# A change to a kernel

A Trainium2 kernel in raw Bass. Each change is traced through the code before it is run; then its result is given, and at the end why.

## The inputs

From the reference program:

~~~python
D_MODEL = 2048
BATCH = 1
SEQ = 256
DEPTH = 2
DEC_BATCH = 8
DEC_SEQ = 8
PAST_LEN = 2048
PAGE_SIZE = 128
N_MIXERS = 2
N_RET_LAYERS = (DEPTH + 1) // 2
N_CONV_LAYERS = DEPTH // 2
N_META = 16
RET_HEADS = 8
RET_DK = D_MODEL // RET_HEADS
RET_DV = 2 * RET_DK
RET_QK = RET_HEADS * RET_DK
RET_V = RET_HEADS * RET_DV
CHUNK = 128
CONV_WIDTH = 3
CONV_E = D_MODEL
ROPE_BASE = 10000.0
LN_EPS = 1e-5
GN_EPS = 1e-6
DEEPNORM_ALPHA = (2.0 * DEPTH) ** 0.25
DEEPNORM_BETA = (8.0 * DEPTH) ** -0.25
kernel_name = "retnet_shortconv_hybrid_step"
_drawn_inputs = setup_inputs
def setup_inputs(seed: int = 0) -> dict:
    key = jax.random.key(seed)
    ks = jax.random.split(key, 13)
    f32 = jnp.float32
    x_prompt = jax.random.normal(ks[0], (BATCH, SEQ, D_MODEL), f32)
    x_sample = jax.random.normal(ks[1], (DEC_BATCH, DEC_SEQ, D_MODEL), f32)
    gam = 1.0 - np.exp2(-5.0 - np.arange(RET_HEADS, dtype=np.float32))
    s_scale = jnp.asarray((1.0 / (1.0 - gam)) ** 0.5, f32)[None, None, :, None, None]
    state_ret = jax.random.normal(ks[2], (N_RET_LAYERS, DEC_BATCH, RET_HEADS, RET_DK, RET_DV), f32) * s_scale
    state_conv = jax.random.normal(ks[3], (N_CONV_LAYERS, DEC_BATCH, CONV_WIDTH - 1, CONV_E), f32)
    meta = jax.random.normal(ks[4], (N_META, D_MODEL), f32)
    w_ret_in = jax.random.normal(ks[5], (N_RET_LAYERS, D_MODEL, 2 * RET_QK + 2 * RET_V), f32) * D_MODEL ** -0.5
    w_ret_out = (jax.random.normal(ks[6], (N_RET_LAYERS, RET_V, D_MODEL), f32)
                 * (2.0 / (RET_V + D_MODEL)) ** 0.5 * DEEPNORM_BETA)
    w_conv_in = jax.random.normal(ks[7], (N_CONV_LAYERS, D_MODEL, 4 * CONV_E), f32) * D_MODEL ** -0.5
    conv_w = jax.random.normal(ks[8], (N_CONV_LAYERS, CONV_WIDTH, CONV_E), f32) * CONV_WIDTH ** -0.5
    w_conv_out = (jax.random.normal(ks[9], (N_CONV_LAYERS, CONV_E, D_MODEL), f32)
                  * (2.0 / (CONV_E + D_MODEL)) ** 0.5 * DEEPNORM_BETA)
    ln_g = 1.0 + 0.02 * jax.random.normal(ks[10], (DEPTH, D_MODEL), f32)
    ln_b = 0.02 * jax.random.normal(ks[11], (DEPTH, D_MODEL), f32)
    return {"x_prompt": x_prompt, "x_sample": x_sample, "state_ret": state_ret, "state_conv": state_conv,
            "meta": meta, "w_ret_in": w_ret_in, "w_ret_out": w_ret_out, "w_conv_in": w_conv_in,
            "conv_w": conv_w, "w_conv_out": w_conv_out, "ln_g": ln_g, "ln_b": ln_b}
def setup_inputs(seed=0):
    import zlib
    import numpy as np
    out = dict(_drawn_inputs(seed))
    spreads = {}
    factors = {}
    for name, (base, spread) in spreads.items():
        noise = np.random.default_rng([zlib.crc32(name.encode()), seed]).standard_normal(out[name].shape)
        drawn = base * np.exp(spread * noise) if base else spread * noise
        out[name] = __import__('jax').numpy.asarray(drawn.astype(out[name].dtype))
    for name, factor in factors.items():
        out[name] = (out[name] * factor).astype(out[name].dtype)
    return out
~~~

## The kernel

This version passes the check below. Parts that the changes do not touch are left out, as marked.

~~~python
import math
from contextlib import ExitStack
import numpy as np
import concourse.bass as bass
from concourse import mybir
F32 = mybir.dt.float32
F32R = mybir.dt.float32r
ALU = mybir.AluOpType
ACT = mybir.ActivationFunctionType
P = 128
D = 2048
KT = D // P
SEQ, META, NB, DSEQ, PAST = 256, 16, 8, 8, 2048
NSAMP = NB * DSEQ
PROMPT = META + SEQ
# ... lines 16 to 18 left out
N = T - CUT
NOUT = N - (WIDTH - 1)
NP_ = PROMPT - CUT
HEADS, DK, DV = 8, 256, 512
DKB, DVB = DK // P, DV // P
# ... lines 24 to 35 left out
CPH = 32
RAW = 4
SPL = 2
NE = KT
CPE = 8
HEAD_CH = HEADS * CPH
# ... lines 42 to 56 stand in the diff
KV_CONV = {(2, 0): 0, (2, 5): 1, (3, 2): 2, (3, 7): 3}
KU_CONV = {(2, 1): 0, (2, 2): 1, (2, 3): 2, (2, 4): 3, (2, 6): 4, (2, 7): 5, (3, 0): 6, (3, 1): 7,
           (3, 3): 8, (3, 4): 9, (3, 5): 10, (3, 6): 11, (4, 0): 12, (4, 1): 13, (4, 2): 14, (4, 3): 15}
PLAIN = 5
KS_AT = {17: (0, 1, 2), 18: (3, 4, 5), 19: (6, 7), 20: (8, 9), 21: (10, 11)}
# ... lines 62 to 64 left out
def due(table, i, first=False, last=False):
    own = [(0, table[i])] if i in table and not last else []
    return own + ([(1, table[i + CPH])] if i + CPH in table and not first else [])
class Count:
    def __init__(self, sem, per=1, credit=0):
        self.sem, self.per, self.credit = sem, per, credit
    def at(self, r, j=1, back=0):
        return r * self.per + (j + self.credit - back * self.per)
def hybrid_step(nc, x_t, w_head, w_conv, w_cout, s_in, tables, trig, consts, lnp, cw, cs_in,
                y_t, s_prompt, s_out, cs_out):
    ctx = ExitStack()
    with ctx:
        def sb(name, shape, dt=F32):
            return ctx.enter_context(nc.sbuf_tensor(name, [P] + shape, dt))
        def count(name, per=1, credit=0):
            return Count(ctx.enter_context(nc.semaphore(name)), per, credit)
        xh, xl = sb("x_hi", [KT, T + 2], F32R), sb("x_lo", [KT, T + 2], F32R)
        acc = sb("residual", [KT, T])
# ... lines 83 to 86 left out
        lnt = sb("ln_params", [2, 2, KT])
        bank_p = [ctx.enter_context(nc.psum_tensor(f"proj{i}", [P, 512], F32)) for i in range(2)]
        bank_q = ctx.enter_context(nc.psum_tensor("qs", [P, 512], F32))
        bank_r = [ctx.enter_context(nc.psum_tensor(f"side{i}", [P, 512], F32)) for i in range(5)]
# ... lines 91 to 97 left out
        def rb(name, shape, dt=F32):
            return ret.enter_context(nc.sbuf_tensor(name, [P] + shape, dt))
# ... lines 100 to 120 left out
        z_hi = qkz[:, 0:DVB * N].rearrange("p (d n) -> p d n", d=DVB)
        z_lo = qkz[:, DVB * N:2 * DVB * N].rearrange("p (d n) -> p d n", d=DVB)
# ... lines 123 to 155 left out
        p_dve = count("proj_read_dve", 20, 2)
# ... lines 157 to 186 left out
        n_x, n_sq = norms("centred", TURN), norms("squared", TURN)
        n_qs, n_qp = norms("square_added", TURN, TURN), norms("square_multiplied")
# ... lines 189 to 199 left out
        def sums_read(n, k):
            return (p_dve.sem, p_dve.at(HEADS - 1, 5 + k)) if n == 0 else (o_read.sem, k + 1)
        def square_used(n, k):
            return (n_qs[n].sem, n_qs[n].at(0, k + 1)) if k < SQS[n] else (n_qp[n].sem, k + 1 - SQS[n])
        def blk(k, n=0):
            c = slice(META if n else CUT, T)
            return acc[:, k, c] if isinstance(k, int) else acc[:, bass.ds(k, 1), c].rearrange("p a n -> p (a n)")
        def cols(ap, n):
            return ap[:, 2 * n:N]
        def conv_done(j, i):
            return j * CPE + (HEAD_CH + SPL + i + 1)
# ... lines 211 to 216 stand in the diff
        def _(sp):
            def load_chunk(base, r, per, i, src):
                sp.wait_ge(w_l.sem, r * per + (base + i + 1))
                sp.dma_start(w_raw[:, i % RAW, :], src).then_inc(w_in[i % RAW].sem, 16)
            for c in range(XC):
                cs = slice(c * KT // XC, (c + 1) * KT // XC)
# ... lines 223 to 237 left out
            def head_loads(h, first):
                for i in range(first, CPH):
# ... lines 240 to 244 left out
                    for n in KS_AT.get(i, ()):
                        stack_rows(n, k_hi, k_lo, 0, k_st, k_ps, ks_in, kp_in)
                    for n in VS_AT.get(i, ()):
# ... lines 248 to 258 left out
            with sp.Fori(0, NE) as j:
                for i in range(CPE):
# ... lines 261 to 271 left out
        def _(pool):
# ... lines 273 to 285 left out
            def store(h, b, back=0):
                pool.wait_ge(s_new.sem, s_new.at(h, 8 * (b // 4) + 4 + b % 4 + 1, back))
                pool.sem_inc(passed.sem, 1)
                pool.dma_start(s_out[b, h - back], sb_[:, b % 4, :, :]).then_inc(sb_out[b % 4].sem, 16)
            def reload(h, b, back=0):
                pool.wait_ge(sb_out[b % 4].sem, sb_out[b % 4].at(h, 16 * (b // 4 + 1), back))
# ... lines 292 to 301 left out
            def add_sum(n, k):
# ... lines 303 to 307 left out
                pool.tensor_tensor(dst, src, blk(k, n), ALU.add).then_inc(n_su[n].sem, 1)
            def add_square(n, slot, made, before):
                pool.wait_ge(n_sq[n].sem, made)
                pool.wait_ge(n_qs[n].sem, before)
                s = cols(ln_qs, n)
                pool.tensor_tensor(s, s, cols(ln_x[:, slot], n), ALU.add).then_inc(n_qs[n].sem, 1)
# ... lines 314 to 367 left out
            with pool.Fori(3, OUT_CH // 4 - 1) as j:
                for i in range(TURN):
                    add_square(1, i, n_sq[1].at(j, i - 5, 1), n_qs[1].at(j, i - 6, 1))
                for e in range(2):
# ... lines 372 to 374 left out
                    pool.tensor_tensor(s, s, blk(2 * j + e, 1), ALU.add).then_inc(n_su[1].sem, 1)
# ... lines 376 to 385 left out
        def _(act):
            def round_chunk(base, r, per, i):
                rounds = per // RAW
                first = base // RAW
                act.wait_ge(w_in[i % RAW].sem, r * (16 * rounds) + 16 * (first + i // RAW + 1))
                act.wait_ge(w_hu.sem, r * per + (base + i + 1))
                act.wait_ge(w_l.sem, r * per + (base + i + 1 - SPL + RAW))
                act.copy(w_hi[:, i % SPL, :], w_raw[:, i % RAW, :]).then_inc(w_h.sem, 1)
# ... lines 394 to 402 left out
            def first_mean():
                act.wait_ge(n_first[1].sem, 1)
                act.activation(cols(ln_c, 1), bank_q[:, 2:N], ACT.Copy, scale=float(KT // FIRST)).then_inc(n_c[1].sem, 1)
# ... lines 406 to 409 left out
            def square(n, slot, made):
                act.wait_ge(n_x[n].sem, made)
                x = cols(ln_x[:, slot], n)
                act.activation(x, x, ACT.Square).then_inc(n_sq[n].sem, 1)
            def head(h, first, last=False):
# ... lines 415 to 421 left out
                def z_round(*js):
                    for j in js:
                        act.wait_ge(z_f.sem, z_f.at(h, j + 1))
                        act.copy(z_hi[:, j, :], tmp[:, j % 2, 0:N]).then_inc(z_h.sem, 1)
                def side(i):
# ... lines 427 to 439 left out
                    if 10 <= i <= 16 and i % 2 == 0:
                        g = 4 + (i - 10) // 2
                        act.wait_ge(w_lu.sem, w_lu.at(h, 2 * g + 2))
                        act.copy(v_t[:, g - 4, :], bank_p[g % 2][:, 0:T]).then_inc(p_act.sem, 1)
# ... lines 444 to 456 left out
                    if i == 17:
                        for m in range(3):
                            rows = KEY[m][1]
                            act.wait_ge(vt_done.sem, vt_done.at(h, m + 1))
                            act.copy(v_hi[0:rows, m, :], bank_r[m][0:rows, :]).then_inc(vn_h.sem, 1)
                    if 18 <= i <= 24 and i % 2 == 0:
                        g = 8 + (i - 18) // 2
                        act.wait_ge(w_lu.sem, w_lu.at(h, 2 * g + 2))
                        act.activation(gate[:, g - 8, :], bank_p[g % 2][:, 0:N], ACT.Silu).then_inc(p_act.sem, 1)
# ... lines 466 to 476 left out
                for i in range(CPH):
                    if i > 1 and i - 1 not in EARLY or i == 1 and not first:
                        round_chunk(0, h, CPH, i)
                    if i in EARLY:
                        round_chunk(0, h, CPH, i + 1)
                    side(i)
                    for t in QS_AT.get(i, ()):
                        s_round(t)
                    if last and i == 25:
                        act.wait_ge(ln_in.sem, 16)
                        act.copy(xh[:, :, T:T + 2], lnt[:, :, 0, :].rearrange("p a k -> p k a")).then_inc(gx_h.sem, 1)
                    if last and i >= 26:
                        gained_hi(i - 26)
                round_chunk(0, h, CPH, CPH)
                if last:
# ... lines 492 to 499 left out
            def norm(first):
                act.activation(gate_touch[:, :], gate_touch[:, :], ACT.Sqrt).then_inc(gate_set.sem, 1)
                for k in range(first, KT):
                    square(1, k % TURN, k + 1)
                act.wait_ge(n_mean[1].sem, 1)
                act.copy(cols(ln_m, 1), bank_r[0][:, 2:N]).then_inc(n_m[1].sem, 1)
# ... lines 506 to 517 left out
            def z_gate(j):
                act.wait_ge(c_n.sem, c_n.at(j, 3))
                act.activation(z_sb[:, :], t_z[:, 0:NOUT], ACT.Silu, bias=gb[:, 2, 1:2]).then_inc(c_z.sem, 1)
            def block_bias(j):
                act.wait_ge(n_s[0].sem, n_s[0].at(j))
# ... lines 523 to 536 stand in the diff
                        act.wait_ge(n_mean[0].sem, 1)
                        act.activation(ln_m[:, :], bank_r[0][:, 0:N], ACT.Copy, scale=-1.0).then_inc(n_m[0].sem, 1)
                        gain_bias(0, 0, bank_p[0], N, 2)
                    if i == 4:
                        act.activation(gate_touch[:, :], gate_touch[:, :], ACT.Sqrt).then_inc(gate_set.sem, 1)
                        gain_bias(0, 1, bank_p[1], N, 3)
                    if i == 6:
                        std(0)
                        act.activation(gate_touch[:, :], gate_touch[:, :], ACT.Silu).then_inc(gate_set.sem, 1)
# ... lines 546 to 560 stand in the diff
                    if i == 3:
                        gain_bias(j, 0, bank_p[0], N, 2)
                    if i == 4:
                        gain_bias(j, 1, bank_p[1], N, 3)
                        c_bias(j)
                    if i == 5:
                        block_bias(j)
                    if i == 6:
# ... lines 569 to 574 stand in the diff
            conv(1, conv_first_end)
            for j in range(2, PLAIN):
                conv(j)
            with act.Fori(PLAIN, NE) as j:
# ... lines 579 to 585 stand in the diff
                        for q in range(TURN):
                            square(1, q, n_x[1].at(j, q - 5, 1))
            for j in range(3):
                out_chunks(j)
            with act.Fori(3, OUT_CH // 4 - 1) as j:
# ... lines 591 to 593 left out
            for k in range(KT):
# ... lines 595 to 597 left out
        def _(dve):
            f = lambda ap: ap.bitcast(F32)
            TT = dve.tensor_tensor
            def rest_chunk(base, r, per, i):
                dve.wait_ge(w_h.sem, r * per + (base + i + 1))
                dve.wait_ge(w_lu.sem, r * per + (base + i + 1))
                TT(w_lo[:, i % SPL, :], w_raw[:, i % RAW, :], f(w_hi[:, i % SPL, :]), ALU.subtract).then_inc(w_l.sem, 1)
            dve.sem_inc(w_l.sem, w_l.credit)
            dve.sem_inc(p_dve.sem, p_dve.credit)
# ... lines 607 to 609 left out
            for c in range(XC):
                cs = slice(c * KT // XC, (c + 1) * KT // XC)
                dve.wait_ge(x_h.sem, c + 1)
                TT(xl[:, cs, 0:T], acc[:, cs, :], f(xh[:, cs, 0:T]), ALU.subtract).then_inc(x_l.sem, 1)
# ... lines 614 to 623 left out
            add = ALU.add
            def kv_update(h, t, back):
                g, r = t // 4, t % 4
                f, d = g // 2, g % 2
                if d == 0:
                    dve.wait_ge(sb_in[r].sem, sb_in[r].at(h, 16 * (f + 1), back))
                dve.wait_ge(kv_done.sem, kv_done.at(h, g + 1, back))
                dve.wait_ge(sd_set.sem, sd_set.at(h, 1, back))
                s = sb_[:, r, d, :]
                dve.scalar_tensor_tensor(s, s, sd_h[:, :], bank_r[1 + r][:, :], ALU.mult, add).then_inc(s_new.sem, 1)
            def centre(k, slot, free):
# ... lines 635 to 637 left out
                TT(cols(ln_x[:, slot], 1), blk(k, 1), cols(ln_c, 1), ALU.subtract).then_inc(n_x[1].sem, 1)
            def centre_blocks(ks):
                for k in ks:
                    dve.wait_ge(*sums_read(1, k))
                    centre(k, k % TURN, square_used(1, k - TURN) if k >= TURN else None)
            def centre_first(ks):
                dve.wait_ge(n_first[0].sem, 1)
                dve.wait_ge(ks_in.sem, ks_in.at(HEADS - 1, ks_in.per))
                dve.wait_ge(vs_in.sem, vs_in.at(HEADS - 1, vs_in.per))
                for k in ks:
                    dve.wait_ge(*sums_read(0, k))
                    if k >= SLOTS:
                        dve.wait_ge(*square_used(0, k - SLOTS))
                    dve.scalar_tensor_tensor(ln_x[:, k % SLOTS], bank_q[:, 0:N], -float(KT // FIRST), blk(k), ALU.mult,
                                             add).then_inc(n_x[0].sem, 1)
# ... lines 653 to 657 left out
            def head(h, first, last=False):
                def q_or_k(i, bank, raw, t_sem, rot_sem, c0):
# ... lines 660 to 662 left out
                    if i == 0:
                        TT(raw[:, 0, :], src, cos, ALU.mult)
                        TT(raw[:, 1, :], src, sin, ALU.mult).then_inc(p_dve.sem, 1)
                    else:
                        TT(tmp[:, 0, 0:n], src, sin, ALU.mult).then_inc(t_sem.sem, 1)
                        TT(tmp[:, 1, 0:n], src, cos, ALU.mult).then_inc(p_dve.sem, 1)
                        dve.wait_ge(t_sem.sem, t_sem.at(h))
                        TT(raw[:, 0, :], raw[:, 0, :], tmp[:, 0, 0:n], ALU.subtract).then_inc(rot_sem.sem, 1)
                        dve.wait_ge(p_dve.sem, p_dve.at(h, 2 if raw is q_raw else 4))
                        TT(raw[:, 1, :], raw[:, 1, :], tmp[:, 1, 0:n], add).then_inc(rot_sem.sem, 1)
                def s_rest(t):
# ... lines 674 to 676 left out
                    TT(s_lo[:, t % 2, :], sa[:, b % 2, t % 2, :], f(s_hi[:, t % 2, :]), ALU.subtract).then_inc(s_l.sem, 1)
                def out_read(c):
                    for e in range(2):
                        if e == 0:
                            dve.wait_ge(o_even.sem, o_even.at(h, c + 1))
# ... lines 682 to 688 stand in the diff
                        q_or_k(0, bank_p[0], q_raw, q_t, q_rot, CUT)
                    if i == 4:
                        dve.wait_ge(w_lu.sem, w_lu.at(h, 4))
                        q_or_k(1, bank_p[1], q_raw, q_t, q_rot, CUT)
# ... lines 693 to 696 left out
                        TT(qs, q_raw[:, :, NP_:N], dec, ALU.mult).then_inc(qs_t.sem, 1)
                        dve.wait_ge(q_h.sem, q_h.at(h))
                        TT(q_lo, q_raw, f(q_hi), ALU.subtract).then_inc(q_l.sem, 1)
                        dve.wait_ge(qz_h.sem, qz_h.at(h))
                        qs4 = qs.rearrange("p d (b r) -> p d b r", b=NB)
                        for d in range(DKB):
                            z = TT(qz_rows[:, d, :, 64:72], qs4[:, d], f(qz_rows[:, d, :, 0:8]), ALU.subtract)
                        z.then_inc(qz_l.sem, 1)
                    if i == 6:
                        dve.wait_ge(w_lu.sem, w_lu.at(h, 6))
                        q_or_k(0, bank_p[0], k_raw, k_t, k_rot, 0)
                    if i == 8:
                        dve.wait_ge(w_lu.sem, w_lu.at(h, 8))
                        q_or_k(1, bank_p[1], k_raw, k_t, k_rot, 0)
                        dve.wait_ge(k_h.sem, k_h.at(h))
                        TT(kt_lo, k_raw, f(kt_hi), ALU.subtract).then_inc(k_l.sem, 1)
                    if i == 9:
                        dve.wait_ge(k_rot.sem, k_rot.at(h, 2))
                        dec = tab[:, KD_AT:KD_AT + T].unsqueeze(1).to_broadcast([P, DKB, T])
                        TT(k_dec, k_raw, dec, ALU.mult).then_inc(k_d.sem, 1)
                    if i == 12:
                        for m in range(3):
                            rows = KEY[m][1]
                            src = (bank_r[3][0:rows, 256 * m:256 * m + 256] if m < 2 else bank_r[4][0:rows, 0:256])
                            dve.wait_ge(kn_h.sem, kn_h.at(h, max(m + 1, 2)))
                            o, hi = k_lo[0:rows, m, :], f(k_hi[0:rows, m, :])
                            TT(o, src, hi, ALU.subtract).then_inc(kn_l.sem, 1)
                    if i in (13, 14):
                        ms = ((0, 1), (2,))[i - 13]
                        for m in ms:
                            rows, n, bank = KEY[m][1], SC[m][1], bank_r[(1, 2, 0)[m]]
# ... lines 728 to 730 left out
                            TT(tmp[0:rows, m % 2, 0:n], bank[0:rows, 0:n], tab[0:rows, M_AT[m]:M_AT[m] + n],
                               ALU.mult).then_inc(a_f.sem, 1)
                        for m in ms:
# ... lines 734 to 736 left out
                            TT(a_lo[0:rows, at], tmp[0:rows, m % 2, 0:n], f(a_hi[0:rows, at]), ALU.subtract).then_inc(a_l.sem, 1)
                    if i == 17:
                        for m in range(3):
                            rows = KEY[m][1]
                            dve.wait_ge(vn_h.sem, vn_h.at(h, m + 1))
                            TT(v_lo[0:rows, m, :], bank_r[m][0:rows, :], f(v_hi[0:rows, m, :]), ALU.subtract).then_inc(vn_l.sem, 1)
                    if i == 19:
# ... lines 744 to 746 left out
                        TT(y_f[:, 1, :], bank_q[:, :], f(y_f[:, 0, :]), ALU.subtract).then_inc(yf_l.sem, 1)
                    if i in (19, 20):
                        for t in ((0, 1), (2,))[i - 19]:
                            rows = QRY[t][1]
                            dve.wait_ge(y_done.sem, y_done.at(h, t + 1))
                            dve.bn_stats(stat[0:rows, t, :], bank_r[t][0:rows, :]).then_inc(y_st.sem, 1)
# ... lines 753 to 755 left out
                    if i == 20:
                        dve.wait_ge(y_ag.sem, y_ag.at(h, 3))
                        dve.tensor_scalar(gvar[:, :], mv[:, :, 1], GN_EPS, None, add).then_inc(y_ve.sem, 1)
                    if i == 21:
                        dve.wait_ge(y_rs.sem, y_rs.at(h))
                        for t in range(3):
                            rows = QRY[t][1]
                            dve.tensor_scalar(y_n[0:rows, t, :], bank_r[t][0:rows, :], mv[0:rows, t, 0:1],
                                              rstd[0:rows, t:t + 1], ALU.subtract, ALU.mult).then_inc(y_nm.sem, 1)
                    if i in (23, 24):
                        for j in range(3) if i == 23 else (3,):
                            dve.wait_ge(yt_done.sem, yt_done.at(h, j + 1))
                            dve.wait_ge(p_act.sem, p_act.at(h, 5 + j))
                            if j >= 2:
                                dve.wait_ge(z_l.sem, z_l.at(h, j - 1))
                            TT(tmp[:, j % 2, 0:N], bank_r[j % 3][:, 0:N], gate[:, j, :], ALU.mult).then_inc(z_f.sem, 1)
                            dve.wait_ge(z_h.sem, z_h.at(h, j + 1))
# ... lines 773 to 780 stand in the diff
                        rest_chunk(0, h, CPH, i)
                    else:
                        if i > 1 or i == 1 and not first:
                            rest_chunk(0, h, CPH, i)
# ... lines 785 to 790 stand in the diff
                        TT(xl[:, :, T:T + 2], lnt[:, :, 0, :].rearrange("p a k -> p k a"), f(xh[:, :, T:T + 2]),
# ... lines 792 to 802 stand in the diff
                head(h, False)
            head(HEADS - 1, False, True)
            def mean_step(n):
                v = [cols(ln_v[:, i], n) for i in range(3)]
                dve.wait_ge(n_m[n].sem, 1)
                if n == 0:
                    dve.scalar_tensor_tensor(v[1], bank_q[:, 0:N], float(KT // FIRST), ln_m[:, :], ALU.mult, add).then_inc(n_f[n].sem, 1)
                else:
                    TT(v[1], cols(ln_m, n), cols(ln_c, n), ALU.subtract).then_inc(n_f[n].sem, 1)
                dve.wait_ge(n_f[n].sem, 1)
                TT(v[0], v[1], v[1], ALU.mult).then_inc(n_f[n].sem, 1)
            def variance(n, bank):
                v = [cols(ln_v[:, i], n) for i in range(3)]
                dve.wait_ge(n_f[n].sem, 2)
                dve.wait_ge(n_qp[n].sem, KT - SQS[n])
                dve.scalar_tensor_tensor(v[0], bank[:, 2 * n:N], LN_EPS, v[0], add, ALU.subtract).then_inc(n_f[n].sem, 1)
# ... lines 819 to 821 left out
            def norm():
# ... lines 823 to 825 left out
                def less(ks):
                    for k in ks:
                        TT(blk(k, 1), blk(k, 1), cols(ln_m, 1), ALU.subtract).then_inc(n_t2[1].sem, 1)
                less(range(LESS, LESS + 2))
                over_std(1)
                less(range(LESS + 2, KT))
                dve.wait_ge(n_f[1].sem, 4)
                for k in range(KT):
                    if k < LESS:
                        dve.wait_ge(n_t[1].sem, k + 1)
                    else:
                        dve.wait_ge(n_t2[1].sem, k - LESS + 1)
                    dve.scalar_tensor_tensor(blk(k, 1), blk(k, 1), lnt[:, 0, 1, k:k + 1], cols(ln_r, 1), ALU.mult,
                                             ALU.mult).then_inc(n_s[1].sem, 1)
            def read_proj(j, q, bank, out, n):
                dve.wait_ge(c_g.sem, c_g.at(j, q + 1))
                dve.scalar_tensor_tensor(out, ln_m[:, N - n:N], gb[:, q, 0:1], bank[:, 0:n], ALU.mult, add).then_inc(c_t.sem, 1)
            def scale_proj(j, q, out, n):
                dve.wait_ge(c_t.sem, c_t.at(j, q + 1))
                TT(out, out, ln_r[:, N - n:N], ALU.mult).then_inc(c_n.sem, 1)
            def weights(j, n):
                return cwt[:, j, n:n + 1] if isinstance(j, int) else w_j[:, n:n + 1]
            def block_params(j):
                at = bass.ds(j, 1)
                if not isinstance(j, int):
# ... lines 851 to 853 left out
            def gated_input(j):
# ... lines 855 to 858 left out
                dve.scalar_tensor_tensor(u[:, 0:NP_], t_v[:, 0:NP_], b, c_sb[:, 0:NP_], add, ALU.mult).then_inc(c_v.sem, 1)
                dve.scalar_tensor_tensor(u_s[:, :, 2:], bs(t_v[:, NP_:N]), b, bs(c_sb[:, NP_:N]), add, ALU.mult).then_inc(c_v.sem, 1)
            def taps(j, ns):
                dve.wait_ge(c_v.sem, c_v.at(j, 2))
                dve.wait_ge(c_st.sem, c_st.at(j))
                if not isinstance(j, int):
                    dve.wait_ge(c_w.sem, c_w.at(j) - PLAIN)
                for n in ns:
                    w0 = weights(j, n)
                    for s, (dst, src) in enumerate(((cv[:, 0:SEQ], u[:, n:n + SEQ]), (cv_s, u_s[:, :, n:n + DSEQ]))):
                        if n == 0:
                            dve.tensor_scalar(dst, src, w0, None, ALU.mult).then_inc(c_x.sem, 1)
                        else:
                            dve.wait_ge(c_x.sem, c_x.at(j, 2 * (n - 1) + s + 1))
                            dve.scalar_tensor_tensor(dst, src, w0, dst, ALU.mult, add).then_inc(c_x.sem, 1)
# ... lines 874 to 877 left out
            def block_norm(j, step):
                if step == 0:
                    TT(blk(j), blk(j), ln_m[:, :], add).then_inc(n_t2[0].sem, 1)
# ... lines 881 to 883 left out
            def gated_output(j):
                dve.wait_ge(c_n.sem, c_n.at(j, 4))
                dve.wait_ge(c_z.sem, c_z.at(j))
                dve.scalar_tensor_tensor(b_z[:, :], t_b[:, 0:NOUT], gb[:, 3, 1:2], z_sb[:, :], add, ALU.mult).then_inc(c_b.sem, 1)
                dve.wait_ge(c_b.sem, c_b.at(j))
                dve.wait_ge(c_x.sem, c_x.at(j, 6))
                TT(m_f[:, :], b_z[:, :], cv[:, :], ALU.mult).then_inc(c_m.sem, 1)
            def conv_first():
                for i in range(CPE):
                    if i:
# ... lines 894 to 900 stand in the diff
                        variance(0, bank_r[3])
                        over_std(0)
                rest_chunk(HEAD_CH, 0, CPE, CPE)
                dve.wait_ge(n_f[0].sem, 4)
                read_proj(0, 0, bank_p[0], c_sb[:, :], N)
                read_proj(0, 1, bank_p[1], t_v, N)
# ... lines 907 to 910 left out
            def conv_first_end(i):
# ... lines 912 to 915 left out
                if i == 1:
                    read_proj(0, 2, bank_r[1], t_z[:, 0:NOUT], NOUT)
                    read_proj(0, 3, bank_r[2], t_b[:, 0:NOUT], NOUT)
# ... lines 919 to 926 left out
            def conv(j, before=None):
                for i in range(CPE):
                    if i:
                        rest_chunk(HEAD_CH, j, CPE, i)
                    if before:
                        before(i)
                    if isinstance(j, int) and (j, i) in KU_CONV:
                        kv_update(HEADS, KU_CONV[j, i], 1)
                    if i == (2 if before else 0):
                        block_params(j)
                    if i == (4 if before else 1):
                        block_norm(j, 0)
                    if i == (5 if before else 2):
                        if not isinstance(j, int):
# ... lines 941 to 961 left out
            def conv_rest(j):
# ... lines 963 to 965 left out
                TT(sq(m_lo[:, at, :]), m_f[:, :], f(sq(m_hi[:, at, :])), ALU.subtract).then_inc(c_ml.sem, 1)
# ... lines 967 to 972 left out
            dve.wait_ge(n_o[0].sem, KT)
            def block_read(j, e):
                dve.wait_ge(w_lu.sem, out_done(j, 2 * e + 1))
                a = blk(2 * j + e, 1)
                dve.scalar_tensor_tensor(a, a, ALPHA, bank_p[e][:, 0:NOUT], ALU.mult, add).then_inc(o_read.sem, 1)
# ... lines 978 to 988 left out
            with dve.Fori(3, OUT_CH // 4 - 2) as j:
                out_chunks(j)
                dve.wait_ge(o_read.sem, o_read.at(j, 2))
                for i in range(TURN):
                    centre(TURN * j + (i - 6), i, (n_qs[1].sem, n_qs[1].at(j, i - 8)))
# ... lines 994 to 998 left out
        def _(pe):
            mm = pe.matmul
# ... lines 1001 to 1007 left out
            def proj(base, r, per, i, bank, n, rhs_h, rhs_l, first, last, by_block=None):
                wh, wl = w(w_hi, i % SPL), w(w_lo, i % SPL)
# ... lines 1010 to 1023 left out
            def kv_multiply(h, g, back):
                f, d = g // 2, g % 2
                if g:
                    pe.wait_ge(s_new.sem, s_new.at(h, 4 * g, back))
                else:
                    pe.wait_ge(ks_in.sem, ks_in.at(h, ks_in.per, back))
                    pe.wait_ge(vs_in.sem, vs_in.at(h, vs_in.per, back))
# ... lines 1031 to 1034 left out
            def first_mean(n):
                pe.wait_ge(n_su[n].sem, FIRST)
                mm(bank_q[:, 2 * n:N], ones, cols(ln_s4, n), start=True, stop=True).then_inc(n_first[n].sem, 1)
            def head(h, first, last=False):
# ... lines 1039 to 1046 left out
                def side(i):
# ... lines 1048 to 1088 left out
                    if i in (22, 23):
# ... lines 1090 to 1099 left out
                        mm(bank_q[:, :], k_ps[:, c], v_ps[:, :], start=False, stop=True).then_inc(st_done.sem, 1)
                    for t in QS_AT.get(i, ()):
# ... lines 1102 to 1107 left out
                        mm(bank_q[:, :], qb, s_hi[:, t % 2, :], start=(t == 0), stop=False)
                        x = mm(bank_q[:, :], qb, s_lo[:, t % 2, :], start=False, stop=(t == 15))
                        x.then_inc(s_q.sem, 1)
                    if i == 19:
                        rows = QRY[2][1]
                        o = bank_r[2][0:rows, :]
                        pe.wait_ge(yf_l.sem, yf_l.at(h))
                        mm(o, fold[:, :], y_f[:, 0, :], start=True, stop=False)
                        mm(o, fold[:, :], y_f[:, 1, :], start=False, stop=False)
# ... lines 1117 to 1122 left out
                    for back, t in due(KV_AT, i, first, last):
                        kv_multiply(h, t, back)
                    if i == 22:
                        y_turn(0, 1, 2)
                def out(i):
                    c = i - 24
                    wh = w_hi[:, i % SPL, :].rearrange("p (k n) -> p k n", k=DVB)
# ... lines 1130 to 1150 stand in the diff
                    if c == 0:
                        hi_rows(1)
                        lo_rows(0)
                    else:
# ... lines 1155 to 1157 left out
                for i in range(24):
                    g, kept = i // 2, i < 4 or i >= 16
                    if i % 2 == 0:
                        if g < 2:
                            pe.wait_ge(p_dve.sem, p_dve.at(h, g - 1))
                        elif g < 6:
                            pe.wait_ge(p_dve.sem, p_dve.at(h, g - 1))
# ... lines 1165 to 1167 left out
                    def ready(k):
                        pe.wait_ge(x_l.sem, (k0 + k) * XC // KT + 1)
                    proj(0, h, CPH, i, bank_p[g % 2], T - c0, lambda k: xh[:, k0 + k, c0:T],
                         lambda k: xl[:, k0 + k, c0:T], i % 2 == 0, i % 2 == 1, ready if first and i < 2 else None)
                    side(i)
                for i in range(24, CPH):
                    out(i)
                    side(i)
                    if last and i == 28:
# ... lines 1177 to 1181 left out
            def norm_parts(n, sq):
                mean = bank_r[0][:, 2 * n:N]
                def squares(ks):
                    for k in ks:
                        pe.wait_ge(n_sq[n].sem, k + 1)
                        mm(sq, ones, cols(ln_x[:, k % (TURN if n else SLOTS)], n), start=False,
                           stop=(k == KT - 1)).then_inc(n_qp[n].sem, 1)
                def means(ks):
                    for k in ks:
                        pe.wait_ge(*sums_read(n, k))
                        x = mm(mean, ones, blk(k, n), start=False, stop=(k == KT - 1))
                    return x
                def start_squares():
                    pe.wait_ge(n_qs[n].sem, n_qs[n].at(0, SQS[n]))
                    mm(sq, ones, cols(ln_qs, n), start=True, stop=False)
                def start_means():
                    pe.wait_ge(n_su[n].sem, SUMS)
                    mm(mean, ones, cols(ln_su, n), start=True, stop=False)
                return squares, means, start_squares, start_means
            def norm(early):
                squares, means, start_squares, start_means = norm_parts(1, bank_q[:, 2:N])
                if early:
                    start_squares()
                    start_means()
                    means(range(SUMS, KT - 1))
                else:
                    squares(range(SUMS, KT - 1))
                    means((KT - 1,)).then_inc(n_mean[1].sem, 1)
                    squares((KT - 1,))
            def conv(j, at, first, after_first=False):
                def group(i):
                    return (0, 1, 0, 1, 0, 0, 1, 1)[i], 8 * (0, 0, 1, 1, 0, 1, 0, 1)[i]
                squares, means, start_squares, start_means = norm_parts(0, bank_r[3][:, 0:N])
                for i in range(CPE):
                    bank, k0 = group(i)
                    bank, c0 = bank_r[1 + bank] if first and i >= 4 else bank_p[bank], (CUT if i < 4 else META)
                    if first and i == 0:
                        pe.wait_ge(gx_l.sem, 1)
                        pe.wait_ge(p_dve.sem, p_dve.at(HEADS - 1, 19))
                    if first and i == 1:
                        pe.wait_ge(p_dve.sem, p_dve.at(HEADS - 1, 20))
                    if not first:
# ... lines 1224 to 1233 left out
                    proj(HEAD_CH, at, CPE, i, bank, T + 2 - c0, lambda k: xh[:, k0 + k, c0:T + 2],
                         lambda k: xl[:, k0 + k, c0:T + 2], i in (0, 1, 4, 6), i in (2, 3, 5, 7),
                         ready if first and i in (0, 2) else None)
                    if isinstance(j, int) and (j, i) in KV_CONV:
                        kv_multiply(HEADS, KV_CONV[j, i], 1)
# ... lines 1239 to 1245 stand in the diff
            conv(1, 1, False, True)
            for j in range(2, PLAIN):
                conv(j, j, False)
            with pe.Fori(PLAIN, NE) as j:
                conv(j, j, False)
            def out_conv(j, first=False):
                for i in range(4):
                    g, k0 = i // 2, 8 * (i % 2)
                    if i == 2 and first:
                        pe.wait_ge(c_t.sem, c_t.at(NE - 1, 4))
                    if i % 2 == 0 and not first:
# ... lines 1257 to 1259 left out
                    proj(HEAD_CH + CONV_CH, j, 4, i, bank_p[g % 2], NOUT, lambda k: m_hi[:, k0 + k, :],
                         lambda k: m_lo[:, k0 + k, :], i % 2 == 0, i % 2 == 1, ready if first and i < 2 else None)
                    if i == 0 and isinstance(j, int) and j == 2:
                        first_mean(1)
                    if i == 2 and isinstance(j, int) and j == OUT_CH // 4 - 1:
# ... lines 1265 to 1273 left out
def head_tables():
# ... lines 1275 to 1283 left out
    for h in range(HEADS):
# ... lines 1285 to 1291 left out
        last = np.where(samp < 0, PROMPT - 1, DSEQ - 1)
# ... lines 1293 to 1349 left out
~~~

## The check

Each version is built for the chip and then run in the instruction-level simulator with its race detector on. The run must end, and the outputs must be finite and agree with the reference within bounds. A version can fail by a data race, a semaphore race, a deadlock, NaN or inf, wrong values, a read of memory that it has not written, or a refusal by the build. The simulator fills memory that was never written with NaN and refuses most reads of bytes that still belong to an earlier tile.

## Change 1, to the kernel above

~~~diff
--- before.py
+++ after.py
@@ -42,15 +42,14 @@
 CONV_CH = NE * CPE
 OUT_CH = KT * 2
 ROWS_U = 10
-FIRST, SUMS, SQS, TURN, LESS = 4, KT - 2, (KT - 2, KT - 2), 3, 13
+FIRST, SUMS, SQS, TURN, LESS = 4, KT - 2, (KT - 3, KT - 2), 3, 13
 SLOTS = 8
-CENTRE_AT = {30: (0,), 31: (1,)}
-CENTRE_CONV = {1: (2, 3, 4), 2: (5, 6, 7, 8), 3: (9, 10, 11, 12), 4: (13, 14, 15)}
+CENTRE_CONV = {0: (0, 1), 1: (2, 3, 4), 2: (5, 6, 7, 8), 3: (9, 10, 11, 12), 4: (13, 14, 15)}
 CONV_W = WIDTH + 2
 QS_AT = {5: (0,), 6: (1,), 7: (2,), 10: (3, 4), 11: (5,), 12: (6, 7), 13: (8,), 14: (9, 10), 15: (11,),
          16: (12, 13), 17: (14,), 18: (15,)}
-KV_AT = {25: 0, 29: 1, 33: 2, 37: 3}
-KU_AT = {26 + t: t for t in range(16)}
+KV_AT = {25: 0, 29: 1, 33: 2, 38: 3}
+KU_AT = {26 + t + t // 8: t for t in range(16)}
 EARLY = (4, 9)
 XC = 8
 KV_NEXT = 2
@@ -211,6 +210,8 @@
         def out_done(j, i):
             return j * 4 + (HEAD_CH + CONV_CH + SPL + i + 1)
         block = ctx.enter_context(nc.Block())
+        def out_bank(c, e):
+            return bank_r[0] if c == 1 and e == 0 else bank_p[e]
         def w(src, slot):
             return src[:, slot, :].rearrange("p (k n) -> p k n", k=8)
         @block.sync
@@ -523,14 +524,12 @@
                 b = cwt[:, j, WIDTH + 1:CONV_W] if isinstance(j, int) else w_j[:, WIDTH + 1:CONV_W]
                 act.activation(blk(j), blk(j), ACT.Identity, bias=b).then_inc(n_o[0].sem, 1)
             def conv_first():
-                for q in CENTRE_AT:
-                    for k in CENTRE_AT[q]:
-                        square(0, k, k + 1)
-                for i in range(CPE):
-                    if i:
-                        round_chunk(HEAD_CH, 0, CPE, i)
+                for i in range(1, CPE):
+                    round_chunk(HEAD_CH, 0, CPE, i)
                     if i == 1:
                         gained_hi(7)
+                        for k in CENTRE_CONV[0]:
+                            square(0, k, k + 1)
                     for k in CENTRE_CONV.get(i, ()):
                         square(0, k % SLOTS, k + 1)
                     if i == 3:
@@ -546,15 +545,15 @@
                         gain_bias(0, 2, bank_r[1], NOUT, 5)
                 round_chunk(HEAD_CH, 0, CPE, CPE)
                 c_bias(0)
+                round_chunk(HEAD_CH, 0, CPE, CPE + 1)
             def conv_first_end():
                 gain_bias(0, 3, bank_r[2], NOUT, 7)
                 z_gate(0)
             def conv(j, before=None):
-                for i in range(CPE):
-                    if i:
-                        round_chunk(HEAD_CH, j, CPE, i)
-                    if i == 1 and before:
-                        before()
+                if before:
+                    before()
+                for i in range(2, CPE):
+                    round_chunk(HEAD_CH, j, CPE, i)
                     if i == 2 and before:
                         conv_hi(0)
                         block_bias(0)
@@ -569,6 +568,7 @@
                         gain_bias(j, 2, bank_p[0], NOUT, 5)
                         z_gate(j)
                 round_chunk(HEAD_CH, j, CPE, CPE)
+                round_chunk(HEAD_CH, j, CPE, CPE + 1)
                 gain_bias(j, 3, bank_p[1], NOUT, 7)
                 conv_hi(j)
             conv_first()
@@ -579,7 +579,8 @@
                 conv(j)
             def out_chunks(j):
                 for i in range(1, 4 if isinstance(j, int) and j == OUT_CH // 4 - 1 else 5):
-                    round_chunk(HEAD_CH + CONV_CH, j, 4, i)
+                    if i > 1 or not isinstance(j, int) or j > 0:
+                        round_chunk(HEAD_CH + CONV_CH, j, 4, i)
                     if i == 2 and isinstance(j, int) and j == 2:
                         first_mean()
                     if i == 1 and not isinstance(j, int):
@@ -682,7 +683,7 @@
                         else:
                             dve.wait_ge(w_lu.sem, w_lu.at(h, 24 + c + 1))
                         a = acc[:, 2 * c + e, CUT:T]
-                        TT(a, a, bank_p[e][:, 0:N], add).then_inc(p_dve.sem, 1)
+                        TT(a, a, out_bank(c, e)[:, 0:N], add).then_inc(p_dve.sem, 1)
                 def side(i):
                     if i == 2:
                         dve.wait_ge(w_lu.sem, w_lu.at(h, 2))
@@ -773,8 +774,6 @@
                             TT(z_lo[:, j, :], tmp[:, j % 2, 0:N], f(z_hi[:, j, :]), ALU.subtract).then_inc(z_l.sem, 1)
                     if i >= 25:
                         out_read(i - 25)
-                    for back, t in due(KU_AT, i, first, last):
-                        kv_update(h, t, back)
                 for i in range(CPH):
                     if i == 24:
                         side(i)
@@ -785,6 +784,8 @@
                         side(i)
                     for t in QS_AT.get(i, ()):
                         s_rest(t)
+                    for back, t in due(KU_AT, i, first, last):
+                        kv_update(h, t, back)
                     if last and i == 25:
                         dve.wait_ge(ln_in.sem, 16)
                         dve.wait_ge(gx_h.sem, 1)
@@ -792,11 +793,10 @@
                            ALU.subtract).then_inc(gx_l.sem, 1)
                     if last and i >= 26:
                         gained_lo(i - 26)
-                    if last and i in CENTRE_AT:
-                        centre_first(CENTRE_AT[i])
                 rest_chunk(0, h, CPH, CPH)
                 out_read(7)
                 if last:
+                    centre_first(CENTRE_CONV[0])
                     gained_lo(6)
             head(0, True)
             with dve.Fori(1, HEADS - 1) as h:
@@ -894,7 +894,8 @@
                         rest_chunk(HEAD_CH, 0, CPE, i)
                     if i == 1:
                         gained_lo(7)
-                    centre_first(CENTRE_CONV.get(i, ()))
+                    if i:
+                        centre_first(CENTRE_CONV.get(i, ()))
                     if i == 5:
                         mean_step(0)
                     if i == 6:
@@ -1130,21 +1131,22 @@
                     wl = w_lo[:, i % SPL, :].rearrange("p (k n) -> p k n", k=DVB)
                     def hi_rows(e):
                         g = 12 + 2 * c + e
+                        o = out_bank(c, e)[:, 0:N]
                         if g < 14:
                             pe.wait_ge(p_act.sem, p_act.at(h, g - 5))
-                        else:
+                        elif c != 1 or e != 0:
                             pe.wait_ge(p_dve.sem, p_dve.at(h, g - 9))
                         for k in range(DVB):
                             if c == 0 and e == 0:
                                 pe.wait_ge(z_l.sem, z_l.at(h, k + 1))
-                            x = mm(bank_p[e][:, 0:N], wh[:, k, P * e:P * e + P], z_hi[:, k, :], start=(k == 0), stop=False)
-                            x = mm(bank_p[e][:, 0:N], wh[:, k, P * e:P * e + P], z_lo[:, k, :], start=False, stop=False)
+                            x = mm(o, wh[:, k, P * e:P * e + P], z_hi[:, k, :], start=(k == 0), stop=False)
+                            x = mm(o, wh[:, k, P * e:P * e + P], z_lo[:, k, :], start=False, stop=False)
                         if e == 1:
                             x.then_inc(w_hu.sem, 1)
                     def lo_rows(e):
                         pe.wait_ge(w_l.sem, w_l.at(h, i + 1))
                         for k in range(DVB):
-                            x = mm(bank_p[e][:, 0:N], wl[:, k, P * e:P * e + P], z_hi[:, k, :], start=False, stop=(k == DVB - 1))
+                            x = mm(out_bank(c, e)[:, 0:N], wl[:, k, P * e:P * e + P], z_hi[:, k, :], start=False, stop=(k == DVB - 1))
                         x.then_inc((o_even if e == 0 else w_lu).sem, 1)
                     pe.wait_ge(w_h.sem, w_h.at(h, i + 1))
                     hi_rows(0)
@@ -1239,7 +1241,7 @@
                     if first and i == 1:
                         start_means()
                         means(range(SUMS, KT)).then_inc(n_mean[0].sem, 1)
-                    if first and i == 4:
+                    if first and i == 5:
                         start_squares()
                         squares(range(SUMS, KT))
             conv(0, 0, True)
~~~

### Trace

1. The diff, hunk by hunk.
 - Constants: `SQS` goes from (14, 14) to (13, 14). `CENTRE_AT` is removed, and blocks 0 and 1 move to `CENTRE_CONV[0]`. `KV_AT` 37 becomes 38. `KU_AT` for t >= 8 moves one chunk later.
 - `out_bank(c, e)`: output column c=1, e=0 goes to `bank_r[0]` instead of `bank_p[0]`.
 - Scalar engine: squares 0 and 1 come after `gained_hi(7)`. `round_chunk(..., CPE + 1)` runs at the end of each conv, conv loops start at 2, and `out_chunks(0)` skips i=1.
 - Vector engine: `out_read` uses `out_bank`. `kv_update` leaves `side` and runs after `rest_chunk` and `s_rest`. `centre_first` for (0, 1) follows `out_read(7)`, and `conv_first` skips i=0.
 - PE: `out` uses `out_bank` and drops the `p_dve` wait for c=1, e=0. `start_squares` and `squares` move from conv chunk 4 to chunk 5.

2. Who reads `bank_r[0]` before the new output column writes it? `z_gate` inputs are read by `bank_r[j % 3]`, so j=3 reads bank 0 at vector i=24. For c=1, e=0, `elif c != 1 or e != 0` drops the wait. Earlier, at c=0, PE ran `pe.wait_ge(z_l.sem, z_l.at(h, k + 1))` for k up to 3. The fourth `z_l` comes from a subtract after `z_h` for j=3, which itself needs `z_f` for j=3, the read of bank 0. So the bank is free by a completed semaphore.

3. Do the `p_dve` numbers still cover `bank_p[0]`? Per head there are 4 q/k reads, then 16 output reads in order (c, e). The c=1, e=1 write (g=15) waits for 6, the c0e1 read. The c=2, e=0 write (g=16) waits for 7, the c1e0 read, which is later than the c0e0 read of `bank_p[0]`, the last one there. c=3, e=0 waits for 9, the c2e0 read. All are ordered. The `o_even` signal for c=1 now comes from the matmul into `bank_r[0]`, through the same `out_bank` call in `lo_rows`, and the read uses the same name. The next head's writers of bank 0 are partly omitted, but the next head's projections wait on `p_dve` values beyond c1e0.

4. Kv turn. KV 3 at 38 is chunk 6 of the next head; `kv_multiply` waits `s_new.at(h, 12)`, so t=11 must finish. t=11 is at 26+11+1=38, vector chunk 6, after `side(6)`, which waits `w_lu.at(h, 6)`, chunks 0..5 only. PE at chunk 6 does its projection, then waits for t=11. t=12 comes at 39, chunk 7, after the PE signal. No cycle. t=15 reads `bank_r[4]` at chunk 10; the PE writers of banks 3 and 4 at chunks 10 to 12 stand in omitted lines. The last head leaves its own updates to `KV_CONV` and `KU_CONV`, which are unchanged.

5. Are rounds duplicated or lost? conv_first rounds 1..7, then 8 (chunk 0 of conv 1), then 9 (chunk 1). conv(1) rounds 2..7, 8, 9. The last conv (j=15) rounds i=9, absolute chunk 256+128+1, which is output chunk 1. `out_chunks(0)` then skips i=1 and does 2, 3, 4; `out_chunks(1)` does 1. Every chunk is rounded once. The `w_in` threshold for j=15, i=9: 15·32 + 16·(64+2+1) = 1552. From the output base: 16·(96+1) = 1552. Equal.

6. Could the earlier round of 9 close a circle? It waits `w_hu` for chunk 7's high use and `w_l` for chunk 7's rest. The vector engine makes rest 7 inside its own loop after PE has used low chunk 5. PE chunk 6 needs the earlier projection reads, whose `c_g` comes from gain_bias 0 and 1 at scalar i=3 and 4. None of these needs `gain_bias(j, 3)`. For conv 1, the old order was already round 1 then `before()`, so nothing changes there.

7. Centring of 0 and 1. `centre_first` waits `n_first[0]`, `ks_in`, `vs_in`, and `sums_read(0, k)`; k=0,1 wait `p_dve` 5 and 6. All precede the new place. The scalar square waits `n_x` >= k+1. Vector `conv_first` at i=0 skips (0, 1), so they are not made twice; counts 1..16 stay in order.

8. Now `SQS[0]` = 13. Who uses it? `start_squares` waits `n_qs[n].at(0, SQS[n])`, so `ln_qs` carries blocks 0..12 if the pool follows the constant (its loop is omitted). PE must then add blocks 13, 14 and 15 directly. The changed line is followed by `squares(range(SUMS, KT))`, and `SUMS` is still `KT - 2` = 14. So PE issues k=14 and k=15 only.

9. Is the count consistent? Each `mm` in `squares` does `.then_inc(n_qp[n].sem, 1)`, so `n_qp[0]` reaches 2. `start_squares` has no increment. `variance(0, bank_r[3])` does `dve.wait_ge(n_qp[n].sem, KT - SQS[n])` = 16-13 = 3. Before the change this was 16-14 = 2, met exactly by the two.

10. Can anything else supply the third increment? `norms("square_multiplied")` has no credit argument, unlike `norms("square_added", TURN, TURN)`. The other printed `squares` calls, in `norm`, are built by `norm_parts(1, ...)` and raise `n_qp[1]`. Were an omitted line to raise `n_qp[0]` it would have to be unneeded by the passing version; the printed protocol has the stop matmul k=15 as the second and last one. So 3 is never reached.

11. What hangs behind it? Vector at conv_first stops in `variance(0, ...)`. `over_std(0)`, `rest_chunk(HEAD_CH, 0, CPE, CPE)` and the `read_proj` calls follow on that queue. Scalar `std(0)` lacks its variance; PE then lacks low weights. No engine can pass. Had the wait let go, block 13's square would be missing from the mean square, but the wait comes first.

12. Weighing: the new `bank_r[0]` use closes through `z_l`, and the early rounds keep their counts. The certain fault is `n_qp[0]` stopping at 2 against a wait for 3, met on every schedule. A bank race in omitted lines is only possible. The forecast is a hang in the first convolution pass.

Verdict before the run: it deadlocks (chance of passing: 4 in 100).

### Result

The version deadlocked.

~~~text
DeadlockException: Deadlock detected!
simulate(): machine quiescent with 46 timeline(s) still parked — deadlock:
  core 0 I-13225: parked on SemWait { wait: SyncWait { sync_type: semaphore, id: 123, ant_name: Some("w_hi_made"), wait_mode: sem_ge_imm, wait_value: Some(264), wait_reg: None }, receive_overhead_ns: 29 }
  core 0 I-13
~~~

## Trying a fix

Steps 8 to 10 found this fault: `variance(0, bank_r[3])` wants `n_qp[0]` at 16-13 = 3, and PE raises it twice. Scalar then stays in `std(0)` at i=6, so `w_hi_made` misses 264 = 256+7+1, chunk 7's rounding. The message is cut after this first wait. PE must multiply block 13 too.

~~~diff
--- before.py
+++ after.py
@@ -1244,5 +1244,5 @@
                     if first and i == 5:
                         start_squares()
-                        squares(range(SUMS, KT))
+                        squares(range(SQS[0], KT))
             conv(0, 0, True)
             conv(1, 1, False, True)
~~~

PE now multiplies squares 13, 14 and 15, so the count reaches 3 and the sum has every block. Block 13 sits in slot 5, which no later block takes, and its wait on `n_sq[0]` is 14. The pool's loop is left out; it likely stops at `SQS[0]`. If it still adds block 13, a race or a wrong variance shows. `norm` keeps `SUMS`, which equals `SQS[1]`, so its counts agree. A race over `bank_r[0]` may have been hidden. Chance of passing: 84 in 100.

The patched version passed the check.

The run confirms that three multiplies by PE meet the wait. It was the simulator's, not a chip's. The patch cures the fault and gives up no part of the change. That the pool's loop stops at `SQS[0]` was a guess at left-out lines, and so was Scalar's place in `std(0)`; the pass bears out the first within the bounds. Writing `SQS[1]` in `norm`, where `squares(range(SUMS, KT - 1))` stands, would remove the same latent slip.

## Why change 1 failed

The rule comes from the code: `dve.wait_ge(n_qp[n].sem, KT - SQS[n])` counts every block whose square, made by Scalar, PE adds to the sum directly, so PE's range has to start at `SQS[n]`. Before the change `SUMS` and `SQS[0]` were both 14, and that equality alone protected `squares(range(SUMS, KT))`. A chip would be harmed too: the Trainium skill's page on debugging hangs lists unsatisfiable semaphore waits as a cause of hangs.

The trace in hindsight. The forecast of a hang was right. Steps 8 to 10 decided it.

Step 2's "`z_gate` inputs are read by `bank_r[j % 3]`" misnames the reader. That read is the head's gate multiply into `tmp`, while `z_gate` reads `t_z`. The bank and the `z_l` argument hold.

Step 1's "conv loops start at 2" does not fit `conv_first`, which uses `range(1, CPE)`.

Step 11's "PE then lacks low weights" misses the first shortage: chunk 7's high weights are not made either. The message does not name the waiter; it is likely PE at chunk 7, since Vector stops before its own `rest_chunk` for 7.

What step 8 says `ln_qs` carries rested on the pool's omitted loop, though the count in steps 9 and 10 did not, and step 4 left omitted writers of banks 3 and 4 open. The patched version keeps the `bank_r[0]` and kv changes, which settles those doubts for the simulator only.

To carry over. When a constant that splits work between two engines changes, recount every range and every wait built on it, including ranges written with a different constant that merely had the same value before.
